# A change to a kernel

A Trainium2 kernel in raw Bass. Each change is traced through the code before it is run; then its result is given, and at the end why.

## The inputs

From the reference program:

~~~python
D_MODEL = 1024
BATCH = 1
SEQ = 512
DEPTH = 2
N_MEM = 256
BLOCK_Q = 128
MIX_WIDTH = D_MODEL
MEM_WIDTH = D_MODEL // 4
MAIN_WIDTH = MIX_WIDTH - MEM_WIDTH
MEM_HEADS = 4
MEM_DIM = MEM_WIDTH // MEM_HEADS
MLA_V = 64
MLA_HEADS = MAIN_WIDTH // MLA_V
MLA_NOPE = 64
MLA_ROPE = 32
MLA_QK = MLA_NOPE + MLA_ROPE
Q_LORA = 384
KV_LORA = 256
ROPE_THETA = 10000.0
MAX_POS_OFFSET = 4096
FOX_DIM = 64
FOX_HEADS = MAIN_WIDTH // FOX_DIM
EPS = 1e-6
N_A = (DEPTH + 1) // 2
N_B = DEPTH // 2
A_IN = Q_LORA + KV_LORA + MLA_ROPE + MEM_WIDTH + MIX_WIDTH
B_IN = 3 * MAIN_WIDTH + FOX_HEADS + MEM_WIDTH + MIX_WIDTH
CHUNK = 64
HGRN_BLOCK = 16
SB_BLOCK = 128
N_EVEN = (DEPTH + 1) // 2
N_ODD = DEPTH // 2
A_HEADS = 4
A_DK = 128
A_DV = 128
A_QK = A_HEADS * A_DK
A_V = A_HEADS * A_DV
B_HEADS = 4
B_HD = 128
B_WIDTH = B_HEADS * B_HD
P_EVEN = 2 * A_QK + 2 * A_V + 3 * B_WIDTH
MIX_EVEN = A_V + B_WIDTH
C_HEADS = 8
C_DQK = 64
C_DV = 128
C_QK = C_HEADS * C_DQK
C_V = C_HEADS * C_DV
def setup_inputs(seed=0):
    out = dict(first_inputs(seed))
    for name, value in second_inputs(seed + 1).items():
        if name != "x":
            out[name + "_2"] = value
    return out
def setup_inputs(seed=0):
    import zlib
    import numpy as np
    out = dict(_drawn_inputs(seed))
    spreads = {}
    factors = {'norm_pre': 2.839,
     'norm_post': 4.898,
     'mem_norm': 8.0,
     'q_norm_a': 6.825,
     'kv_norm_a': 4.431,
     'ada_b_2': 2.892,
     'norm_mix_g_2': 8.0,
     'norm_ffn_g_2': 8.0,
     'hgrn_norm_g_2': 8.0,
     'odd_conv_b_2': 64.0,
     'odd_norm_g_2': 64.0,
     'ffn_conv_b_2': 21.402,
     'final_g_2': 8.195,
     'odd_conv_w_2': 5.505}
    for name, (base, spread) in spreads.items():
        noise = np.random.default_rng([zlib.crc32(name.encode()), seed]).standard_normal(out[name].shape)
        drawn = base * np.exp(spread * noise) if base else spread * noise
        out[name] = jnp.asarray(drawn.astype(out[name].dtype))
    for name, factor in factors.items():
        out[name] = (out[name] * factor).astype(out[name].dtype)
    return out
~~~

## The kernel

This version passes the check below. Parts that the changes do not touch are left out, as marked.

~~~python
from contextlib import ExitStack
import numpy as np
import concourse.bass as bass
from concourse import mybir
P = 128
S = 512
NB = S // P
D = 1024
KT = D // P
M = 256
DEPTH = 2
EPS = 1e-6
HEADS = 12
# ... lines 14 to 16 left out
HD = 64
MAIN = HEADS * HD
# ... lines 19 to 23 left out
GROUP = 32
RING = 3
SPLIT = 2
CHUNK = 256
# ... lines 28 to 38 left out
WIDE = [S - P * j for j in range(NB)]
OFF = [0, 512, 896, 1152]
# ... lines 41 to 85 left out
    before = np.where(t <= s, -1e30, 0.0).astype(np.float32)
    return np.concatenate([c, m.reshape(P, -1), before], axis=1)
def weight_plan(a):
    def k8(name, w, lo, hi):
        v = w.rearrange("(t p) n -> p t n", p=P)
        return [(name, v[:, :, c:min(c + CHUNK, hi)], KT, min(CHUNK, hi - c)) for c in range(lo, hi, CHUNK)]
    plan = []
    ada = [("ada", c[1], KT, CHUNK) for l in range(DEPTH) for c in k8("ada", a["ada_w_2"][l], 0, 6 * D)]
    def add(chunks, behind=()):
        for n, c in enumerate(chunks):
            plan.append(c)
            for _ in range(behind[n] if n < len(behind) else 0):
                plan.append(ada.pop(0))
    for l in range(DEPTH):
        add(k8("mem.v", a["w_mem_kv"][l], M, 2 * M))
    for l in reversed(range(DEPTH)):
        add(k8("mem.k", a["w_mem_kv"][l], 0, M))
    w = a["w_in_a"][0]
    add(k8("in_a.cq", w, 0, 256) + k8("in_a.cq", w, 256, 512) + k8("in_a.kr", w, 512, 672)
        + k8("in_a.qm", w, 672, 928))
    add(k8("in_a.gate", w, 928, 1952))
    q = a["w_q_up_a"][0].rearrange("(t p) (h n) -> p t h n", p=P, n=NOPE + ROPE)
    add([("q_rope", q[:, :, :, NOPE:], 3, HEADS * ROPE), ("q_nope", q[:, :, 0:4, 0:NOPE], 3, 4 * NOPE),
         ("q_nope", q[:, :, 4:HEADS, 0:NOPE], 3, (HEADS - 4) * NOPE)])
    kv = a["w_kv_up_a"][0].rearrange("(t p) (h n) -> p t h n", p=P, n=NOPE + HD)
    add([("kv_up", kv[:, :, :, 0:NOPE], 2, MAIN), ("kv_up", kv[:, :, :, NOPE:NOPE + HD], 2, MAIN)])
    add(k8("out_a", a["w_out"][0], 0, D), (0, 1, 1, 1))
# ... lines 113 to 120 stand in the diff
                          ("vb", 3072, ()), ("ga", 1536, (1, 1))):
        add(k8("even." + name, w, lo, lo + 512), behind)
    add(k8("even_out", a["even_w_out_2"][0], 0, D), (0, 1))
    def ffn(l):
        w = a["ffn_w_in_2"][l]
        v = a["ffn_w_out_2"][l].rearrange("(t p) n -> p t n", p=P)
        for lo, hi in FFN_PARTS:
            pairs = zip(k8(f"ffn{l}.a", w, lo * P, hi * P), k8(f"ffn{l}.g", w, FFN + lo * P, FFN + hi * P))
# ... lines 129 to 136 left out
    add(k8("odd.qk", w, 0, 256) + k8("odd.gates", w, 3008, 3088) + k8("odd.qk", w, 256, 1024) + k8("odd.v", w, 1024, 2048)
# ... lines 138 to 152 left out
def keys(h, i):
# ... lines 154 to 160 left out
        self.eng, self.seen = eng, {}
    def wait_ge(self, sem, value):
        if self.seen.get(sem.name, 0) < value:
            self.eng.wait_ge(sem, value)
            self.seen[sem.name] = value
class Chain:
    def __init__(self, eng, sem):
        self.eng, self.sem, self.n = eng, sem, 0
    def step(self, ins):
        ins.then_inc(self.sem, 1)
# ... lines 171 to 176 left out
def two_block_kernel(nc, a, out):
    plan = weight_plan(a)
# ... lines 179 to 181 left out
    with ExitStack() as ctx:
        def sb(name, shape, dt=F32):
            return ctx.enter_context(nc.sbuf_tensor(name, shape, dt))
        def sem(name):
            return ctx.enter_context(nc.semaphore(name))
# ... lines 187 to 189 left out
        ring = sb("ring", [P, RING, KT * CHUNK])
# ... lines 191 to 211 left out
        wh = sb("wh", [P, SPLIT, KT * CHUNK], F32R)
        wl = sb("wl", [P, SPLIT, KT * CHUNK], F32R)
# ... lines 214 to 239 left out
        cq, ckv = at("cq", 48, 3, S), at("ckv", 54, 2, S)
        cqs, ckvs, kr = pair("cqs", 80, 86, 3, S), pair("ckvs", 92, 96, 2, S), at("kr", 100, S)
        rt, qr = at("rt", 48, 4, S), at("qr", 106, HEADS * ROPE // P, S)
        qf, kf = at("qf", 0, HEADS, S), at("kf", 24, HEADS, S)
        v1 = at("v1", 48, NB, MAIN)
        gate = at("gate", 60, KT, S)
        qm = at("qm", 76, 2, S)
# ... lines 247 to 250 left out
        xb = pair("xb", 80, 96, KT, S)
# ... lines 252 to 292 left out
        landed = [sem(f"chunk_landed{n}") for n in range(RING)]
# ... lines 294 to 298 left out
        wh_ready, wl_ready, w_part = sem("weights_high_part"), sem("weights_low_part"), sem("chunk_part_used")
# ... lines 300 to 304 left out
        nmx_ready, rinv_ready, probs_ready = sem("neg_max_ready"), sem("inverse_sum_ready"), sem("probs_ready")
        last_ready = sem("last_block_ready")
        angle_ready, sin_ready = sem("angle_ready"), sem("sin_ready")
        kr_ready, rope_done, kf_ready = sem("rotary_key_ready"), sem("rope_done"), sem("keys_ready")
# ... lines 309 to 321 left out
        den_squared, ml_var, ml_rs = sem("den_squared"), sem("head_variances"), sem("head_scales")
        dec_exp, dec_masked, dec_arg = sem("decay_exp"), sem("decay_masked"), sem("decay_argument")
# ... lines 324 to 329 stand in the diff
        conv_ready, gelu_ready = sem("conv_ready"), sem("gelu_ready")
        stored, out_normed = sem("stored"), sem("out_normed")
        tiles, index, chunks, rotation = [], {}, [], []
        released, tile_chunk, mark = [], [], {}
        def wait_emptied(eng, key):
            _, owner, nth, _ = tiles[index[key]]
            eng.wait_ge(emptied[owner], nth + 1)
# ... lines 337 to 347 left out
        def _(eng):
# ... lines 349 to 369 left out
            def warm(count, aside=False, n=S):
                if not count:
                    return
                if aside:
                    pe.wait_ge(ssq_taken, counts["hn"])
                elif len(rotation) >= ROT:
                    free(rotation[-ROT])
                b = ssq_bank if aside else banks[len(rotation) % ROT]
                for _ in range(count):
                    eng.matmul(b[:, 0:n], ident, consts[:, 0:n], start=True, stop=True)
# ... lines 380 to 392 left out
            def done(ins):
                ins.then_inc(filled, 1)
            def chunk(stage):
                n = len(chunks)
                name, _, kt, cols = plan[n]
                assert name == stage, (name, stage)
                chunks.append("pe")
                while len(chunks) < len(plan) and plan[len(chunks)][0] == "ada":
                    chunks.append("ada")
                    counts["ada"] += 1
                m = len(released)
                released.append(None)
                pe.wait_ge(wl_ready, m + 1)
                return m, [v[:, m % SPLIT, 0:kt * cols].rearrange("p (t n) -> p t n", t=kt) for v in (wh, wl)]
            def chunk_done(m, part=None):
                released[m] = (filled, len(tiles)) if part is None else (w_part, part)
            def ada_sums(lag):
                while counts["sum"] < counts["ada"] - lag:
                    j = counts["sum"]
                    pe.wait_ge(ada_done, j + 1)
                    taken = sum(j >= n for n in ADA_UNTIL)
                    if taken:
                        pe.wait_ge(mod_ready, taken)
                    for half in range(2):
                        mm = eng.matmul(mod_bank[:, 2 * j + half:2 * j + half + 1],
                                        acc[:, j % ACC, half * P:(half + 1) * P], ones[:, 0:1], start=True, stop=True)
                    mm.then_inc(ada_summed, 1)
                    counts["sum"] += 1
# ... lines 421 to 426 left out
            def features(key, owner, ws, cols, xs, kts, ready, n=S):
                b = bank(key, owner)
                for k in range(kts):
                    pe.wait_ge(xl_ready, SPLIT_AT[ready] + k + 1)
                    mm = three(b[0:cols.stop - cols.start, 0:n], ws, cols, xs, k, slice(0, n), k == 0, k == kts - 1)
                done(mm)
            def tokens(key, owner, ws, cols, xs, kts, blk, ready):
                b = bank(key, owner)
                pe.wait_ge(xl_ready, SPLIT_AT[ready] + kts)
                for k in range(kts):
                    mm = three(b[:, 0:cols.stop - cols.start], ws, cols, xs, k, slice(blk * P, (blk + 1) * P),
                               k == 0, k == kts - 1, swap=True)
                done(mm)
# ... lines 440 to 463 left out
            def ssq_summed():
# ... lines 465 to 467 left out
                counts["sq_sum"] += 3
                pe.wait_ge(sq_added, counts["sq_sum"])
# ... lines 470 to 476 stand in the diff
                    for t, b in enumerate(bs):
# ... lines 478 to 483 stand in the diff
                warm(fill)
                for _ in range(nchunks):
                    m, ws = chunk(stage)
                    cols = ws[0].shape[2]
                    if tok:
                        for b in range(NB):
                            tokens((stage, t, b), owner, ws, slice(0, cols), xs, KT, b, ready)
                        t += 1
                    elif cols == CHUNK:
                        wide([(stage, t), (stage, t + 1)], owner, ws, xs, KT, ready)
                        t += 2
                    else:
                        features((stage, t), owner, ws, slice(0, cols), xs, KT, ready)
                    chunk_done(m)
                    if lag is not None:
                        ada_sums(lag)
# ... lines 500 to 592 left out
            project("in_a.gate", 4, "act", "x_a", xa, lag=1, fill=3)
            m, ws = chunk("q_rope")
            for j in range(3):
                features(("qr", j), "act", ws, slice(j * P, (j + 1) * P), cqs, 3, "cq")
            chunk_done(m)
            h = 0
            for pairs in (2, 4):
                m, ws = chunk("q_nope")
# ... lines 601 to 606 left out
                        done(eng.matmul(b[:, :], rot4, qr[:, h // 2 - 1, :], start=True, stop=True))
                chunk_done(m)
            m, ws = chunk("kv_up")
# ... lines 610 to 622 stand in the diff
                        wait_emptied(pe, ("kT", DEPTH - 1))
                    for g, blocks in enumerate(BLOCKS):
                        b = bank(("s", l, h, g), "act")
                        for i in blocks:
                            kd, n, at_col = (NOPE + ROPE, HD + 2)[l], keys(h, i), column(h, i)
                            first, last = i == blocks[0], i == blocks[-1]
                            if h < HEADS:
# ... lines 630 to 646 left out
                def transposes(h):
                    par = h % 2
                    for g, blocks in enumerate(BLOCKS):
# ... lines 650 to 654 left out
                        for i in blocks:
                            for j in range(keys(h, i) // P):
# ... lines 657 to 660 left out
                def apply(pair, part):
                    heads = (2 * pair, 2 * pair + 1)
                    if part == 0:
                        if pair:
# ... lines 665 to 670 stand in the diff
                    else:
                        opened(("o", l, pair), "dve", ssq_bank)
                    nk = NB if heads[0] < HEADS else 2
                    for j in applied(pair, part):
                        first = j * P if heads[0] < HEADS else 0
                        for h in heads:
                            o = ssq_bank[HD * (h % 2):HD * (h % 2) + HD, first:S]
                            at_col = j * turned(h) + first
                            if h < HEADS:
                                v = v1[:, j, h * HD:(h + 1) * HD]
                            else:
                                v = vm[:, l, j, (h - HEADS) * HD:(h - HEADS + 1) * HD]
# ... lines 683 to 686 left out
                stage, ready = ("out_a", "out_b")[l], ("y_a", "y_b")[l]
                places = {}
                def outputs(c, m, ws, ts, ks):
                    for k in ks:
                        pe.wait_ge(xl_ready, SPLIT_AT[ready] + k + 1)
# ... lines 692 to 698 left out
                                tile_chunk[-1] = m
                                done(mm)
                for h in range(16):
# ... lines 702 to 709 stand in the diff
                first = chunk(stage)
                outputs(0, *first, range(2), range(5))
                transposes(15)
# ... lines 713 to 715 left out
                second = chunk(stage)
                outputs(1, *second, range(1), range(6))
                outputs(0, *first, range(2), range(7, KT))
                chunk_done(first[0])
                ada_sums(1)
                outputs(1, *second, range(1), range(6, KT))
                outputs(1, *second, range(1, 2), range(KT))
                chunk_done(second[0])
                ada_sums(1)
# ... lines 725 to 733 stand in the diff
                    m, ws = chunk(stage)
                    if c < 3:
                        wide([(stage, 2 * c + t) for t in range(2)], "act", ws, ys, KT, ready)
                    else:
                        for t in range(2):
                            features((stage, 2 * c + t), "act", ws, slice(t * P, (t + 1) * P), ys, KT, ready)
                    chunk_done(m)
                    ada_sums(1)
                ssq_summed()
                warm(2)
                norm_spread((post_scaled, KT * (l + 1)))
                warm(1)
                if l == 0:
                    return
                for t in range(KT):
                    ssq(t, KT)
                    warm(int(t < KT - 1), n=S // 2)
                warm(2)
                norm_spread((scaled, KT * (l + 1)))
                warm(3)
            out_first(0)
            m, ws = chunk("in_b.gate")
            wide([("in_b.gate", t) for t in range(2)], "dve", ws, xb, KT, "x_b", behind=lambda k: ssq(k, KT))
            chunk_done(m)
            m, ws = chunk("in_b.f")
            features(("f",), "dve", ws, slice(0, P), xb, KT, "x_b")
            chunk_done(m)
# ... lines 761 to 763 left out
            done(eng.matmul(b[:, 0:NB], var[:, k % 2, :], ident.rearrange("p (g r) -> p g r", r=GROUP)[:, :, 0],
                            start=True, stop=True))
# ... lines 766 to 779 stand in the diff
                project("even." + name, 2, "act", "x_even", xe, lag=1)
            project("even.ia", 2, "act", "x_even", xe, tok=True, lag=1)
            ada_sums(0)
# ... lines 783 to 924 left out
            def out_second(stage, parts, xs, ready, last):
                for c in range(4):
                    bs = [bank(stage + (2 * c + t,), "dve") for t in range(2)]
                    k0 = 0
                    for i in range(parts):
# ... lines 930 to 935 left out
                        for k, t in order:
                            pe.wait_ge(xl_ready, SPLIT_AT[ready] + k0 + k + 1)
# ... lines 938 to 1070 left out
        def transposed(eng, who, l, h, owner):
            for g in (0, 1) if owner == "act" else (2,):
# ... lines 1073 to 1075 left out
                for i in BLOCKS[g]:
# ... lines 1077 to 1081 left out
                    ins = eng.activation(dst, src, ACT.Copy) if owner == "act" else eng.tensor_copy(dst, src)
                ins.then_inc(emptied[owner], 1)
        @block.sync
        def _(eng):
# ... lines 1086 to 1089 left out
            for n, (name, src, kt, cols) in enumerate(plan):
                if n == DEPTH:
                    eng.dma_start(x_tok[:], a["x"][0].rearrange("(b p) d -> p b d", p=P)).then_inc(loaded_x, 16)
                if n >= RING:
                    user = chunks[n - RING]
                    sp.wait_ge({"pe": wl_ready, "ada": ada_done, "mem": mem_low}[user], chunks[:n - RING + 1].count(user))
                dst = ring[:, n % RING, 0:kt * cols].rearrange("p (t n) -> p t n", t=kt)
                if len(src.shape) == 4:
                    for t in range(kt):
                        eng.dma_start(dst[:, t, :].rearrange("p (h n) -> p h n", h=src.shape[2]), src[:, t]
                                      ).then_inc(landed[n % RING], 16)
                    continue
                eng.dma_start(dst, src).then_inc(landed[n % RING], 16)
# ... lines 1103 to 1109 left out
        def _(eng):
# ... lines 1111 to 1114 left out
            pe_at = [n for n, c in enumerate(plan) if c[0] not in ("ada", "mem.v", "mem.k")]
            load_vectors(eng, 0)
            eng.dma_start(bf[0:HEADS, 0:1], a["b_f"].rearrange("a h -> h a")).then_inc(loaded_p, 16)
            eng.dma_start(bf[0:16, 1:2], a["odd_gate_b_2"].rearrange("a h -> h a")).then_inc(loaded_p, 16)
            eng.dma_start(pos_i[:, :], a["positions"][0].partition_broadcast(P)).then_inc(loaded_p, 16)
            def split_weights(upto):
                while used["w"] < min(upto, len(released)):
                    m = used["w"]
                    n = pe_at[m]
                    act.wait_ge(*(released[m - SPLIT] if m >= SPLIT else (filled, mark["mem.v"])))
                    act.wait_ge(landed[n % RING], landing[n])
                    w = plan[n][2] * plan[n][3]
                    h = w // 2 if m in halved else 0
                    eng.activation(wh[:, m % SPLIT, h:w], ring[:, n % RING, h:w], ACT.Copy).then_inc(wh_ready, 1)
                    used["w"] += 1
            def split_half(m):
                n = pe_at[m]
                act.wait_ge(*released[m - SPLIT])
                act.wait_ge(landed[n % RING], landing[n])
                h = plan[n][2] * plan[n][3] // 2
                eng.activation(wh[:, m % SPLIT, 0:h], ring[:, n % RING, 0:h], ACT.Copy).then_inc(wh_half, 1)
                halved.append(m)
            def empty(key, out, func=ACT.Copy, part=None, owner="act", **kw):
                split_weights(tile_chunk[index[key]] + 2)
                b = take(act, key, owner)
                eng.activation(out, b[:, :] if part is None else b[part], func, **kw).then_inc(emptied[owner], 1)
            def high(src, dst, sem_in=None, value=0):
                if sem_in is not None:
# ... lines 1143 to 1170 left out
            def split_memory(n, dst):
                act.wait_ge(landed[n % RING], landing[n])
                eng.activation(dst, ring[:, n % RING, :], ACT.Copy).then_inc(mem_high, 1)
# ... lines 1174 to 1215 left out
            for t in range(5):
                wait_emptied(act, ("cq", t))
                square(cq[:, t, :] if t < 3 else ckv[:, t - 3, :])
# ... lines 1219 to 1222 left out
            for t in range(2):
                high(ckv[:, t, :], ckvs[0][:, t, :], cq_normed, 3 + t + 1)
            eng.activation(cs[:, :], vecs[:, 0:KT], ACT.Silu).then_inc(cs_ready, 1)
            act.wait_ge(const_ready, 2)
            for t in range(KT):
                empty(("in_a.gate", t), gate[:, t, :], ACT.Silu)
            for j in range(3):
                empty(("qr", j), qr[:, j, :])
            for name, dst in (("q", qf), ("k", kf)):
                for h in range(0, HEADS, 2):
                    split_weights(tile_chunk[index[(name, h)]] + 2)
# ... lines 1234 to 1251 stand in the diff
                            for i in blocks:
                                n, c, po = keys(h, i), column(h, i), packed(h, i)
                                ins = eng.activation(probs[:, par, po:po + n], b[:, c:c + n], ACT.Exp,
# ... lines 1255 to 1260 stand in the diff
                        wait_emptied(act, ("o", l, t))
# ... lines 1262 to 1268 stand in the diff
                high(gate[:, KT - 1, :], ys[0][:, KT - 1, :])
                load_roots()
                for t in range(KT):
                    split_weights(tile_chunk[index[(stage, t)]] + 2)
# ... lines 1273 to 1276 left out
                split_weights(tile_chunk[index[(stage, KT - 1)]] + 3)
                root()
                for t in range(KT):
# ... lines 1280 to 1283 left out
                    if l == 0:
                        eng.activation(xb[0][:, t, :], x[:, t, :], ACT.Copy, scale=vec("norm_pre", KT + t)
# ... lines 1286 to 1298 left out
            empty(("token_rs",), token_rs[:, :], part=(slice(0, P), slice(0, NB)))
            def silu(t):
                split_weights(tile_chunk[index[("in_b.gate", t)]] + 2)
                wait_emptied(act, ("in_b.gate", t))
                eng.activation(gate[:, t, :], gate[:, t, :], ACT.Silu).then_inc(silu_done, 1)
            for t in range(2):
                silu(t)
            act.wait_ge(loaded_p, 48)
            split_weights(tile_chunk[index[("f",)]] + 3)
            wait_emptied(act, ("f",))
            eng.activation(frow[0:HEADS, 0, :], frow[0:HEADS, 0, :], ACT.Identity, bias=bf[0:HEADS, 0:1]
                           ).then_inc(f_scaled, 1)
            act.wait_ge(f_scaled, 1)
            log_of(frow[0:HEADS, 0, :], frow[0:HEADS, 1, :], f_log)
            half_bank = (slice(0, P), slice(0, CHUNK))
            wait_emptied(act, ("token_rs",))
            for s in range(3):
# ... lines 1316 to 1332 stand in the diff
                for t in range(KT):
                    used["n"] += 1
# ... lines 1335 to 1341 left out
            for t in range(4):
                empty(("even.qa", t), hq[:, t, :])
            for t in range(4):
                split_weights(tile_chunk[index[("even.fa", t)]] + 2)
# ... lines 1346 to 1450 left out
            for g in range(NB):
                ins = eng.activation(floors[g * GROUP:g * GROUP + 8, :], grow[6][0:8, g * P:(g + 1) * P], ACT.Exp,
                                     scale=-2.0)
            ins.then_inc(floor_rows, 1)
# ... lines 1455 to 1470 left out
            for h in range(ML_HEADS):
# ... lines 1472 to 1474 left out
                for j in range(NB):
                    ins = eng.activation(dec[h % 2][:, OFF[j]:OFF[j] + WIDE[j]], ho[:, h, j * P:S], ACT.Relu,
                                         bias=ngcol[:, j, h:h + 1])
                ins.then_inc(dec_arg, 1)
# ... lines 1479 to 1498 left out
        def _(eng):
# ... lines 1500 to 1503 left out
            def ada_steps(count):
                for _ in range(count):
                    j = used["ada"]
                    n = ada_at[j]
                    w = ring[:, n % RING, :].rearrange("p (t n) -> p t n", t=KT)
                    dve.wait_ge(cs_ready, 1)
                    dve.wait_ge(landed[n % RING], landing[n])
                    if j >= ACC:
                        dve.wait_ge(ada_summed, j - ACC + 1)
                    s = acc[:, j % ACC, :]
                    chain.link(eng.tensor_scalar(s, w[:, 0, :], cs[:, 0:1], None, ALU.mult))
                    for k in range(1, KT):
                        ins = eng.scalar_tensor_tensor(out=s, in0=w[:, k, :], scalar=cs[:, k:k + 1], in1=s,
                                                       op0=ALU.mult, op1=ALU.add)
                        if k < KT - 1:
                            chain.link(ins)
                        else:
                            ins.then_inc(ada_done, 1)
                    used["ada"] += 1
            def add_squares(pair):
                i = used["squares"]
                dve.wait_ge(sq_ready, i + 2)
                if pair == 0:
                    ins = eng.tensor_tensor(sq_sum[:, :], sq[:, i % 2, :], sq[:, (i + 1) % 2, :], ALU.add)
                else:
                    dve.wait_ge(sq_added, used["pairs"])
                    chain.link(eng.tensor_tensor(sq_sum[:, :], sq_sum[:, :], sq[:, i % 2, :], ALU.add))
                    ins = eng.tensor_tensor(sq_sum[:, :], sq_sum[:, :], sq[:, (i + 1) % 2, :], ALU.add)
                ins.then_inc(sq_added, 1)
# ... lines 1533 to 1549 left out
            def scale_by(k, src, dst, gains, ready, n=S):
                rs = root_of(k)
                for t, g in enumerate(gains):
                    eng.scalar_tensor_tensor(out=dst[:, t, 0:n], in0=src[:, t, 0:n], scalar=g, in1=rs[:, 0:n],
                                             op0=ALU.mult, op1=ALU.mult).then_inc(ready, 1)
# ... lines 1555 to 1557 left out
            def low(src, dst, shift=None):
# ... lines 1559 to 1562 left out
                if shift is None:
                    eng.tensor_tensor(lo, src, hi, ALU.subtract).then_inc(xl_ready, 1)
# ... lines 1565 to 1586 left out
            def empty(key, out, part=None):
                b = take(dve, key, "dve")
                eng.tensor_copy(out, b[:, :] if part is None else b[part]).then_inc(emptied["dve"], 1)
# ... lines 1590 to 1595 left out
            def low_memory(n, hi, lo):
                dve.wait_ge(mem_high, n + 1)
                eng.tensor_tensor(lo, ring[:, n % RING, :], hi.bitcast(F32), ALU.subtract).then_inc(mem_low, 1)
# ... lines 1599 to 1645 left out
            lows(ckv, ckvs, 2)
# ... lines 1647 to 1655 left out
            for j in range(3):
                if j == 1:
                    dve.wait_ge(kr_ready, 1)
                if j == 2:
                    dve.wait_ge(rope_done, 4)
                turned_parts(("qrot", j), qr[:, j, :], j % 2, slice(0, P))
                for i in range(P // ROPE):
# ... lines 1663 to 1669 stand in the diff
                        dve.wait_ge(silu_done, KT)
                    else:
                        wait_emptied(dve, ("in_a.gate", KT - 1))
                    eng.tensor_tensor(gate[:, pair, :], b[:, :], gate[:, pair, :], ALU.mult
                                      ).then_inc(emptied["dve"], 1)
                for h in range(16 + 1):
                    par = h % 2
                    if h < 16:
                        scale = (MLA_SCALE, 1.0)[l] if h < HEADS else HD ** -0.5
                        for g, blocks in enumerate(BLOCKS):
                            b = peek(dve, ("s", l, h, g))
                            for i in blocks:
                                c = column(h, i)
                                chain.step(eng.reduce_max(mx[:, par, i:i + 1], b[:, c:c + keys(h, i)], AX_X))
                            chain.settle()
                            group = slice(blocks[0], blocks[-1] + 1)
                            eng.tensor_scalar(nmx[:, par, group], mx[:, par, group], -scale, None, ALU.mult
                                              ).then_inc(nmx_ready, 1)
                        wait_emptied(dve, ("s", l, h, 2))
                        eng.reciprocal(rinv[:, par, :], rsum[:, par, :]).then_inc(rinv_ready, 1)
                        dve.wait_ge(rinv_ready, l * 16 + h + 1)
# ... lines 1691 to 1696 stand in the diff
                        transposed(eng, dve, l, h - 1, "dve")
                    for t in EARLY.get(h, ()):
                        low(gate[:, t, :], (ys[0][:, t, :], ys[1][:, t, :]))
                    if h == 16:
                        transposed(eng, dve, l, h - 1, "dve")
                outputs(KT - 1)
            attention(0)
            def out_first(l):
                low(gate[:, KT - 1, :], (ys[0][:, KT - 1, :], ys[1][:, KT - 1, :]))
                for pair in range(3):
                    ada_steps(1)
# ... lines 1708 to 1725 left out
            def scaled_rows(key, dst, part=slice(0, P), scale=None):
                b = tiles[index[key]][3][part, :]
                if scale is None:
                    return eng.tensor_tensor(dst, b, rows_rs[part, :], ALU.mult)
                return eng.scalar_tensor_tensor(out=dst, in0=b, scalar=scale, in1=rows_rs[part, :], op0=ALU.mult, op1=ALU.mult)
            def empty_scaled(key, dst, part=slice(0, P)):
                take(dve, key, "dve")
                scaled_rows(key, dst, part).then_inc(emptied["dve"], 1)
            wait_emptied(dve, ("rs", 5))
            for t in range(2):
                empty_scaled(("in_b.gate", t), gate[:, t, :])
            empty_scaled(("f",), frow[0:HEADS, 0, :], slice(0, HEADS))
            ada_steps(1)
            def log_sigmoid(z, t, lf, s_log):
                dve.wait_ge(s_log, 1)
                chain.link(eng.scalar_tensor_tensor(out=lf, in0=z, scalar=0.0, in1=t, op0=ALU.min, op1=ALU.subtract))
            wait_emptied(dve, ("f",))
            fr = [frow[0:HEADS, n, :] for n in range(6)]
            log_sigmoid(fr[0], fr[1], fr[2], f_log)
# ... lines 1745 to 1754 stand in the diff
            for name, dst, scale in (("in_b.q", qf, HD ** -0.5), ("in_b.k", kf, 1.0)):
                if dst is kf:
                    dve.wait_ge(frows_moved, 16 * 2 * HEADS)
                for t in range(6):
                    if t % 2 == 0:
                        ada_steps(1)
# ... lines 1761 to 1767 stand in the diff
                cols = slice(24 * n, 24 * n + 24)
                dve.wait_ge(ada_summed, ADA_UNTIL[n])
# ... lines 1770 to 1783 left out
            eng.tensor_tensor(lbt[:, 0, :], lb_in, lb_in, ALU.subtract).then_inc(lb_diff, 1)
# ... lines 1785 to 1855 left out
            def softplus(h):
# ... lines 1857 to 1859 left out
                for j in range(3):
# ... lines 1861 to 1863 left out
                    ins = eng.scalar_tensor_tensor(out=soft[:, c], in0=b[:, 0:n], scalar=0.0, in1=lnb[:, c],
                                                   op0=ALU.max, op1=ALU.add)
                ins.then_inc(soft_ready, 1)
# ... lines 1867 to 1932 left out
            eng.tensor_tensor(gr[4], gr[0], gr[6], ALU.subtract).then_inc(grows_ready, 1)
# ... lines 1934 to 1940 left out
            for t in range(KT):
# ... lines 1942 to 1945 left out
                for k in range(1, 4):
                    ins = eng.scalar_tensor_tensor(out=u, in0=qk_raw[:, t, k:k + S], scalar=wcol(k, t), in1=u,
# ... lines 1948 to 1950 left out
                    else:
                        ins.then_inc(qk_conv, 1)
# ... lines 1953 to 1993 left out
        def _(eng):
            pool = Engine(eng)
            low_done = [0]
            pe_at = [n for n, c in enumerate(plan) if c[0] not in ("ada", "mem.v", "mem.k")]
            def low_weights(upto):
                while low_done[0] < min(upto, len(released)):
                    m = low_done[0]
                    n = pe_at[m]
                    w = plan[n][2] * plan[n][3]
                    h = w // 2 if m in halved else 0
                    if h:
                        pool.wait_ge(wh_half, halved.index(m) + 1)
                        eng.tensor_tensor(wl[:, m % SPLIT, 0:h], ring[:, n % RING, 0:h],
                                          wh[:, m % SPLIT, 0:h].bitcast(F32), ALU.subtract)
                    pool.wait_ge(wh_ready, m + 1)
# ... lines 2009 to 2014 stand in the diff
            eng.dma_start(masks_f[:], a["const_f32"][:, C_COLS:]).then_inc(loaded_masks, 16)
            low_weights(tile_chunk[index[("in_a.gate", KT - 1)]] + 2)
            peek(pool, ("in_a.gate", KT - 1))
            pool.wait_ge(kr_ready, 1)
# ... lines 2019 to 2027 stand in the diff
                        eng.tensor_scalar(w, w, rinv[:, par, i:i + 1], None, ALU.mult).then_inc(probs_ready, 1)
            def residual(l):
# ... lines 2030 to 2032 left out
            attention(0)
            low_weights(tile_chunk[index[("out_a", KT - 1)]] + 3)
            pool.wait_ge(xl_ready, SPLIT_AT["x_b"] + KT)
            for t in (qf, kf):
                eng.dma_start(t[HD:HD + 2, :, :].rearrange("p h s -> p (h s)").rearrange("p (r c) -> p r c", c=P),
                              a["const_f32"][0:2 * HEADS * NB, C_ONE:C_ONE + P].rearrange("(p r) c -> p r c", p=2)
                              ).then_inc(frows_set, 16)
            attention(1)
            low_weights(mark["att1"] + 5)
# ... lines 2042 to 2056 left out
            def triangle(v, op, last):
                for j in range(NB):
                    d = v[:, OFF[j]:OFF[j] + P]
                    ins = eng.affine_select(out=d, in_=d, compare_op=op, fill=0.0, base=0, pattern=[[1, P]],
                                            channel_multiplier=-1)
                ins.then_inc(last, 1)
# ... lines 2063 to 2068 left out
            def zero_pads(first):
                pool.wait_ge(scaled, first)
                for n in range(2):
                    ins = eng.memset(a_raw[n][:, 0:2], 0.0)
                ins.then_inc(pads, 1)
# ... lines 2074 to 2118 left out
~~~

## The check

Each version is built for the chip and then run in the instruction-level simulator with its race detector on. The run must end, and the outputs must be finite and agree with the reference within bounds. A version can fail by a data race, a semaphore race, a deadlock, NaN or inf, wrong values, a read of memory that it has not written, or a refusal by the build. The simulator fills memory that was never written with NaN and refuses most reads of bytes that still belong to an earlier tile. The race detector takes semaphore waits and drains, with what follows from them, as order. Queue order serves between TensorE's matmuls and transposes, except in the row-tile case below; on another engine it does not order a compute instruction's write after an earlier compute instruction's read, whatever the distance. It also counts as data races, when nothing orders them, two engines on one PSUM bank and 32-partition quadrant, reads included; two matmuls from different row tiles of one tiling mode into one bank and quadrant; and two Pool instructions in which different Q7 cores both read or both write the same 16 partitions, the cores being counted from each operand's start partition. A wait on an engine's compute instruction covers its earlier compute instructions. Most reads of SBUF or PSUM bytes last written under another tensor's name are refused, padding included.

## Change 1, to the kernel above

~~~diff
--- before.py
+++ after.py
@@ -113,8 +113,8 @@
     w = a["w_in_b"][0]
     gates = k8("in_b.gate", w, 2572, 3596)
     add(gates[:1] + k8("in_b.f", w, 3 * MAIN, 3 * MAIN + P))
-    add(k8("in_b.v", w, 2 * MAIN, 3 * MAIN) + k8("in_b.qm", w, 2316, 2572) + gates[1:] + k8("in_b.q", w, 0, MAIN)
-        + k8("in_b.k", w, MAIN, 2 * MAIN), 13 * (1,))
+    add(k8("in_b.v", w, 2 * MAIN, 3 * MAIN) + k8("in_b.qm", w, 2316, 2572) + gates[1:3] + k8("in_b.q", w, 0, MAIN)
+        + k8("in_b.k", w, MAIN, 2 * MAIN) + gates[3:], (1, 1, 1, 2) + 8 * (1,))
     add(k8("out_b", a["w_out"][1], 0, D), (0, 1, 1, 1))
     w = a["even_w_in_2"][0]
     for name, lo, behind in (("qa", 0, (0, 1)), ("fa", 512, (1, 1)), ("ia", 1024, (1, 1)), ("qb", 2048, ()), ("kb", 2560, ()),
@@ -324,6 +324,7 @@
         maxima_stored, maxima_spread = sem("gate_maxima_stored"), sem("gate_maxima_spread")
         qk_conv, qk_silu, qk_pads, pads = sem("qk_conv"), sem("qk_ready"), sem("qk_pads"), sem("conv_pads")
         f_scaled, silu_done, rs_kept = sem("forget_rows_biased"), sem("gate_silu"), sem("row_scales_kept")
+        x_read = sem("first_tiles_of_x_read")
         x_shared = sem("residual_added_by_pool")
         post_scaled, mem_normed, cq_normed = sem("post_scaled"), sem("mem_normed"), sem("cq_normed")
         mem_high, mem_low = sem("memory_weights_high"), sem("memory_weights_low")
@@ -470,7 +471,7 @@
                 group_sums(sq_sum, range(NB), True, False).then_inc(sq_used, 1)
                 for t in (KT - 2, KT - 1):
                     ssq(t, KT)
-            def wide(keys, owner, ws, xs, kts, ready, n=S, behind=None):
+            def wide(keys, owner, ws, xs, kts, ready, n=S, behind=None, signal=(None, None)):
                 bs = [bank(key, owner) for key in keys]
                 for k in range(kts):
                     pe.wait_ge(xl_ready, SPLIT_AT[ready] + k + 1)
@@ -478,6 +479,8 @@
                         mm = three(b[:, 0:n], ws, slice(t * P, (t + 1) * P), xs, k, slice(0, n), k == 0, k == kts - 1)
                         if k == kts - 1:
                             done(mm)
+                    if k == signal[0]:
+                        mm.then_inc(signal[1], 1)
                     if behind is not None:
                         behind(k)
             def project(stage, nchunks, owner, ready, xs, tok=False, lag=None, fill=0, t=0):
@@ -610,13 +613,20 @@
             for t in range(6):
                 features(("k", 2 * t), "act", ws, slice(t * P, (t + 1) * P), ckvs, 2, "ckv")
             chunk_done(m)
-            m, ws = chunk("kv_up")
-            for c in range(2):
-                for blk in range(NB):
-                    tokens(("v", c, blk), "act", ws, slice(384 * c, 384 * (c + 1)), ckvs, 2, blk, "ckv")
-            chunk_done(m)
-            mark["att0"] = len(released)
-            def attention(l):
+            def values():
+                m, ws = chunk("kv_up")
+                for c in range(2):
+                    for blk in range(NB):
+                        tokens(("v", c, blk), "act", ws, slice(384 * c, 384 * (c + 1)), ckvs, 2, blk, "ckv")
+                chunk_done(m)
+                mark["att0"] = len(released)
+            def last_gates():
+                m, ws = chunk("in_b.gate")
+                wide([("in_b.gate", t) for t in (6, 7)], "dve", ws, xb, KT, "x_b", signal=(2, x_read))
+                chunk_done(m)
+                ada_sums(1)
+                mark["att1"] = len(released)
+            def attention(l, behind):
                 def scores(h):
                     if h == HEADS:
                         wait_emptied(pe, (("in_a.qm", "in_b.qm")[l], 1))
@@ -665,6 +675,8 @@
                             wait_emptied(pe, ("o", l, pair - 1))
                         else:
                             pe.wait_ge(ssq_taken, counts["hn"])
+                            for c in range(2 if l == 0 else 0):
+                                wait_emptied(pe, ("v", c, NB - 1))
                         for h in heads:
                             for g in range(3):
                                 wait_emptied(pe, ("t", l, h, g))
@@ -702,8 +714,8 @@
                     scores(h)
                     if h >= 3:
                         apply((h - 3) // 2, (h - 3) % 2)
-                    if h == 1:
-                        warm((6, 9)[l], aside=True)
+                    if h == 0:
+                        behind()
                     if h >= 1:
                         transposes(h - 1)
                 apply(6, 1)
@@ -725,9 +737,7 @@
             pe.wait_ge(const_ready, 4)
             pe.wait_ge(kf_ready, 16)
             pe.wait_ge(rope_done, HEADS)
-            for c in range(2):
-                wait_emptied(pe, ("v", c, NB - 1))
-            attention(0)
+            attention(0, values)
             def out_first(l):
                 stage, ready = ("out_a", "out_b")[l], ("y_a", "y_b")[l]
                 for c in range(2, 4):
@@ -766,14 +776,13 @@
             ada_sums(1)
             project("in_b.v", 3, "act", "x_b", xb, tok=True, lag=1)
             project("in_b.qm", 1, "dve", "x_b", xb, lag=1)
-            project("in_b.gate", 3, "dve", "x_b", xb, lag=1, t=2)
+            project("in_b.gate", 2, "dve", "x_b", xb, lag=1, t=2)
             project("in_b.q", 3, "dve", "x_b", xb, lag=1)
             project("in_b.k", 3, "dve", "x_b", xb, lag=1)
-            mark["att1"] = len(released)
             for s in range(3):
                 wait_emptied(pe, ("in_b.v", s, NB - 1))
             pe.wait_ge(frows_moved, 16 * 2 * HEADS)
-            attention(1)
+            attention(1, last_gates)
             out_first(1)
             ada_sums(0)
             for name in ("qa", "fa"):
@@ -1234,18 +1243,21 @@
                     b = take(act, (name, h), "act")
                     eng.activation(dst[0:NOPE, h, :], b[0:NOPE, :], ACT.Copy)
                     eng.activation(dst[0:NOPE, h + 1, :], b[NOPE:P, :], ACT.Copy).then_inc(emptied["act"], 1)
-            act.wait_ge(rope_done, HEADS)
-            for c in range(2):
-                for blk in range(NB):
-                    empty(("v", c, blk), v1[:, blk, 384 * c:384 * (c + 1)], part=(slice(0, P), slice(0, 384)))
-            def attention(l):
-                split_weights(mark[f"att{l}"] + 2)
+            def empty_values():
+                act.wait_ge(rope_done, HEADS)
+                for c in range(2):
+                    for blk in range(NB):
+                        empty(("v", c, blk), v1[:, blk, 384 * c:384 * (c + 1)], part=(slice(0, P), slice(0, 384)))
+            def attention(l, behind):
+                split_weights(mark[f"att{l}"] + 1)
                 for h in range(16 + 1):
                     if h < 16:
                         par = h % 2
                         scale = (MLA_SCALE, 1.0)[l] if h < HEADS else HD ** -0.5
                         for g, blocks in enumerate(BLOCKS):
                             b = take(act, ("s", l, h, g), "act")
+                            if l and h == 0 and g == 0:
+                                act.wait_ge(x_read, 1)
                             act.wait_ge(nmx_ready, (l * 16 + h) * 3 + g + 1)
                             if h >= 2:
                                 peek(act, ("t", l, h - 2, 2))
@@ -1255,6 +1267,9 @@
                                                      bias=nmx[:, par, i:i + 1], scale=scale,
                                                      accum_out=rsum[:, par, i:i + 1])
                             ins.then_inc(emptied["act"], 1)
+                    if h == 0:
+                        behind()
+                        split_weights(mark[f"att{l}"] + 2)
                     if 1 <= h < 16:
                         transposed(eng, act, l, h - 1, "act")
                     for t in EARLY.get(h, ()):
@@ -1262,7 +1277,7 @@
                         high(gate[:, t, :], ys[0][:, t, :])
                     if h == 16:
                         transposed(eng, act, l, h - 1, "act")
-            attention(0)
+            attention(0, empty_values)
             def out_first(l):
                 stage = ("out_a", "out_b")[l]
                 wait_emptied(act, ("o", l, KT - 1))
@@ -1316,17 +1331,20 @@
                 for b in range(NB):
                     empty(("in_b.v", s, b), v1[:, b, CHUNK * s:CHUNK * (s + 1)], part=half_bank,
                           scale=token_rs[:, b:b + 1])
-            for t in range(2, KT):
+            for t in range(2, 6):
                 silu(t)
                 act.wait_ge(frows_set, 32)
                 act.wait_ge(frows_ready, 1)
-                for h in (2 * t - 4, 2 * t - 3):
+                for h in range(3 * t - 6, 3 * t - 3):
                     eng.dma_start(qf[HD:HD + 1, h, :], frow[h:h + 1, 3, :]).then_inc(frows_moved, 16)
                     eng.dma_start(kf[HD + 1:HD + 2, h, :], frow[h:h + 1, 4, :]).then_inc(frows_moved, 16)
             for name in ("in_b.q", "in_b.k"):
                 for t in range(6):
                     split_weights(tile_chunk[index[(name, t)]] + 2)
-            attention(1)
+            def last_silu():
+                for t in range(6, KT):
+                    silu(t)
+            attention(1, last_silu)
             out_first(1)
             def shift(l, part, tmp, dst):
                 act.wait_ge(mod_ready, 1 + 2 * l + part // 3)
@@ -1663,7 +1681,7 @@
                     part = slice(i * ROPE, (i + 1) * ROPE)
                     eng.tensor_tensor(qf[ropes, 4 * j + i, :], rt[part, j % 2, :], rt[part, 2 + j % 2, :], ALU.add
                                       ).then_inc(rope_done, 1)
-            def attention(l):
+            def attention(l, behind=None):
                 def outputs(pair):
                     b = take(dve, ("o", l, pair), "dve")
                     if l:
@@ -1691,6 +1709,8 @@
                         po, n = packed(h, NB - 1), keys(h, NB - 1)
                         w = probs[:, par, po:po + n]
                         eng.tensor_scalar(w, w, rinv[:, par, NB - 1:NB], None, ALU.mult).then_inc(last_ready, 1)
+                    if h == 0 and behind is not None:
+                        behind()
                     if h >= 4 and h % 2 == 0:
                         outputs((h - 4) // 2)
                     if 1 <= h < 16:
@@ -1745,10 +1765,10 @@
             chain.link(eng.memset(fr[5], 1.0))
             chain.link(eng.tensor_tensor_scan(fr[3], fr[5], fr[2], 0.0, ALU.mult, ALU.add))
             eng.tensor_scalar(fr[4], fr[3], -1.0, None, ALU.mult).then_inc(frows_ready, 1)
-            ada_steps(3)
+            ada_steps(4)
             for t in range(2):
                 empty_scaled(("in_b.qm", t), qm[:, t, :])
-            for t in range(2, KT):
+            for t in range(2, 6):
                 if t % 2 == 0:
                     ada_steps(1)
                 empty_scaled(("in_b.gate", t), gate[:, t, :])
@@ -1761,7 +1781,10 @@
                     take(dve, (name, t), "dve")
                     scaled_rows((name, t), dst[0:HD, 2 * t, :], slice(0, HD), scale)
                     scaled_rows((name, t), dst[0:HD, 2 * t + 1, :], slice(HD, P), scale).then_inc(emptied["dve"], 1)
-            attention(1)
+            def empty_last_gates():
+                for t in range(6, KT):
+                    empty_scaled(("in_b.gate", t), gate[:, t, :])
+            attention(1, empty_last_gates)
             out_first(1)
             def modulation(l, half):
                 n = 2 * l + half
@@ -2009,6 +2032,17 @@
                     eng.tensor_tensor(wl[:, m % SPLIT, h:w], ring[:, n % RING, h:w],
                                       wh[:, m % SPLIT, h:w].bitcast(F32), ALU.subtract).then_inc(wl_ready, 1)
                     low_done[0] += 1
+            def low_piece(q):
+                m = low_done[0]
+                n = pe_at[m]
+                w = plan[n][2] * plan[n][3] // 4
+                c = slice(q * w, (q + 1) * w)
+                pool.wait_ge(wh_ready, m + 1)
+                ins = eng.tensor_tensor(wl[:, m % SPLIT, c], ring[:, n % RING, c], wh[:, m % SPLIT, c].bitcast(F32),
+                                        ALU.subtract)
+                if q == 3:
+                    ins.then_inc(wl_ready, 1)
+                    low_done[0] += 1
             load_vectors(eng, 1)
             low_weights(1)
             wait_emptied(pool, ("xT", KT - 1))
@@ -2019,9 +2053,11 @@
             eng.dma_start(kf[ropes, :, :], kr[ropes, :].unsqueeze(1).to_broadcast([ROPE, HEADS, S])
                           ).then_inc(kf_ready, 16)
             def attention(l):
-                low_weights(mark[f"att{l}"] + 2)
+                low_weights(mark[f"att{l}"] + 1)
                 for h in range(16):
                     par = h % 2
+                    if 4 <= h < 8:
+                        low_piece(h - 4)
                     pool.wait_ge(rinv_ready, l * 16 + h + 1)
                     for i in range(NB - 1):
                         w = probs[:, par, packed(h, i):packed(h, i) + keys(h, i)]
~~~

### Trace

1. Hunks in order.
 - Plan: the fourth gate chunk moves behind `in_b.k`; `behind` becomes `(1, 1, 1, 2) + 8 * (1,)`.
 - New semaphore `x_read`; `wide` gains `signal`.
 - PE: `values` and `last_gates` become callbacks run after `scores(0)`; the wait for emptied `v` tiles moves into `apply`; `warm(..., aside=True)` goes.
 - `project("in_b.gate")` has 2 chunks; `mark["att1"]` is set in `last_gates`.
 - ACT: `empty_values` and `last_silu` run after the exps of h=0; weight splits go from `+2` to `+1` then `+2`; row DMAs become three heads per t.
 - DVE: `ada_steps(4)`, gate tiles 6 and 7 emptied after h=0.
 - Pool: `low_piece` at h=4..7.

2. Plan counts. Chunks are v 3, qm 1, gates 2, q 3, k 3, gate 1, so 13. `behind` has 12 entries with sum 3+2+8=13, as before. The order is v0 a1 v1 a2 v2 a3 qm a4 a5 g1 a6 g2 a7 q0 a8 q1 a9 q2 a10 k0 a11 k1 a12 k2 a13 g3 out0 out1. PE consumes q and k before `last_gates`, so `assert name == stage` holds.

3. Does the DVE do enough ada steps? `out_a` has three behind it and `out_first` does three. The step after `("f",)` is a1. Then 4 gives a2..a5, gates 2 give a6, a7, q gives a8..a10, k gives a11..a13. This matters because out1 reuses the ring slot of the chunk three before it, a13. ACT needs out1 inside attention, and a13 is done before the DVE takes k tile 4. Some lines of `out_first` are left out; the printed steps give this count.

4. PE side: after qm, `ada_sums(1)` needs up to a4, available before the DVE takes qm. After g1 it needs a5, already done. After g2 it needs a6, done before gate 4 is taken. After k2 it needs up to a12. `last_gates` adds no ada, so its `ada_sums(1)` does nothing new.

5. Ring loads. a5 follows a3 in its slot. g2 needs a5, q0 needs a6, g3 needs a12, out0 needs k2's low part, out1 needs a13. None needs work later than its own consumer. At the last k tiles `split_weights(tile_chunk + 2)` reaches g3, whose wh slot waits for `released` of k1. This closes.

6. Attention entry, l=1. `mark["att1"]` is g3+1, the same number as formerly. ACT `split_weights(mark+1)` reaches out0, waiting on k2's matmuls, which PE issues before scores. Pool `low_weights(mark+1)` covers g3 and out0. out1 needs `released[g3]` and is split after `last_silu`, by when ACT has waited for both gate tiles. At l=0 out_a0 waits on `kv_up` part one and out_a1 on the values chunk, after `empty_values`. No cycle is found.

7. `x_read` cycle? ACT at l=1, h=0 waits for it before emptying s0 group 0. PE has taken three score banks and then asks for two gate banks before its first gate matmul. With `free(rotation[-ROT])` the second gate bank is the fifth new one. With ROT of at least 5 it frees a `k` tile, already owed by the DVE independently of ACT; with 4 it would wait on s0 and close a cycle. ROT's value is left out. Eight banks less `ssq_bank` and `mod_bank` permit six, so nothing printed shows a cycle.

8. Is the range under `x_read` right? Score widths sum to 512+384+256+128=1280 fp32, 5120 bytes. An xb tile is 2048 bytes, so three tiles hold one parity if `probs` starts where xb does. Its address is left out, but the semaphore name and k==2 agree with that size. `mm` at k=2 is the last matmul of tile 7; the Trainium skill (TensorE page) says matmuls complete in program order, so all reads for k 0..2 are over. h=1 writes the other parity after `silu(7)`, which waits for gate 7 emptied, hence for every xb read. Transposed outputs come after PE `transposes(0)`, later than the gates.

9. l=0 overlap: `ckvs` occupies 92..100 and is read by `values` after scores(0). `cqs` at 80..92 is finished before attention. A 5 KiB parity from 80 ends at 85, so h=0 does not reach 92. h=1 exps follow the v empties in ACT order, with their filled waits. Does h=0 exp lose the `rope_done` wait? PE waits `rope_done, HEADS` before scores, and `take` on the scores carries it. v1 overlays rt at 48, and `empty_values` waits `rope_done` itself.

10. v1 before use: `apply` with pair 0, part 0 and l=0 waits for `("v", c, NB-1)` for both c, before any v1 read. ACT empties blocks in order, so these cover all eight. Removing the aside warm leaves `ssq_taken` waited in the same `apply` branch.

11. Eviction order must match `tiles`. ACT owner order in PE: s0 groups, v tiles, s1, t0; ACT executes exactly that. DVE owner: k tiles, gates 6 and 7, then t0 group 2; `behind` runs at h==0, before `transposed(h-1)` at h=1. The nth counts agree. The DVE waits for s0 group 2 to be emptied before its gate evictions, and ACT reaches `silu(6)` only afterwards, with no opposing wait. `silu_done` totals 2+4+2=8=KT, and `outputs(0)` at h=4 waits for it. `rows_rs` still serves the k tiles just before; no printed write intervenes, though its placement is left out.

12. Row DMAs: t=2..5 give heads 0..2, 3..5, 6..8, 9..11. Twelve heads, 24 DMAs, 16*24=384, equal to `16 * 2 * HEADS`. ACT reaches them after gate 5, which the DVE empties before its k wait.

13. `low_piece`: low_done equals mark+1 at h=4, i.e. out1, 2048 columns, pieces of 512. `wh_ready` m+1 comes after h=0. Even for a halved chunk ACT's full-part increment follows the half. Only q=3 increments `wl_ready`; a wait on it covers the earlier pieces, for PE reads and for SP ring reuse. The slot's previous readers are covered through `released` behind `wh_ready`. All operands are SBUF on Pool from partition 0, which is legal. PE needs `second` only after all heads, and its completion needs only h=7 on Pool, whose probs come independently. The later `low_weights` continues at the next m.

14. Weighing: no printed line yields a certain fault. The riskiest new access is the h=0 exp over the first xb tiles, closed by `act.wait_ge(x_read, 1)` and by gate 7's eviction for h=1. Residual doubt is the unseen ROT and the placements of `probs` and `rows_rs`. The forecast is a pass.

Verdict before the run: it passes the check (chance of passing: 84 in 100).

### Result

The version passed the check.

## Why change 1 passed

A near version failed with a data race:

~~~text
RaceCondition: Single-core race (core 0)
WRITE(probs_84) without proper synchronization with prior op READ(xbh_89) which is PE instruction #2193, but this WRITE is only synchronized with PE instructions through #2186.
Prior Instruction I-2741 :  PE Matmult out=[dt.float32@bank2_set:[[512, 128], [1, 512]]] in=[dt.float32r@xbh_89_set:[[4096, 128], [1, 512]], dt.float32r@wl_set+2048:[[4096, 128], [1, 128]]] start_tensor_calc=False stop_tensor_calc=False tile_size=(128, 128) tile_position=(0, 0) 
[cut]
~~~

From that version to this one:

~~~diff
--- before.py
+++ after.py
@@ -325,4 +325,5 @@
         qk_conv, qk_silu, qk_pads, pads = sem("qk_conv"), sem("qk_ready"), sem("qk_pads"), sem("conv_pads")
         f_scaled, silu_done, rs_kept = sem("forget_rows_biased"), sem("gate_silu"), sem("row_scales_kept")
+        x_read = sem("first_tiles_of_x_read")
         x_shared = sem("residual_added_by_pool")
         post_scaled, mem_normed, cq_normed = sem("post_scaled"), sem("mem_normed"), sem("cq_normed")
@@ -471,5 +472,5 @@
                 for t in (KT - 2, KT - 1):
                     ssq(t, KT)
-            def wide(keys, owner, ws, xs, kts, ready, n=S, behind=None):
+            def wide(keys, owner, ws, xs, kts, ready, n=S, behind=None, signal=(None, None)):
                 bs = [bank(key, owner) for key in keys]
                 for k in range(kts):
@@ -479,4 +480,6 @@
                         if k == kts - 1:
                             done(mm)
+                    if k == signal[0]:
+                        mm.then_inc(signal[1], 1)
                     if behind is not None:
                         behind(k)
@@ -619,5 +622,8 @@
                 mark["att0"] = len(released)
             def last_gates():
-                project("in_b.gate", 1, "dve", "x_b", xb, lag=1, t=6)
+                m, ws = chunk("in_b.gate")
+                wide([("in_b.gate", t) for t in (6, 7)], "dve", ws, xb, KT, "x_b", signal=(2, x_read))
+                chunk_done(m)
+                ada_sums(1)
                 mark["att1"] = len(released)
             def attention(l, behind):
@@ -1251,4 +1257,6 @@
                         for g, blocks in enumerate(BLOCKS):
                             b = take(act, ("s", l, h, g), "act")
+                            if l and h == 0 and g == 0:
+                                act.wait_ge(x_read, 1)
                             act.wait_ge(nmx_ready, (l * 16 + h) * 3 + g + 1)
                             if h >= 2:
~~~

The easiest place to break is the new overlap between the last gate projection and the first softmax. `last_gates` runs on PE behind `scores(0)`, so ACT can write the exps of head 0 while PE still reads `xb`. The failing message shows that `probs` shares bytes with `xbh`.

In the near version ACT was covered only for the score matmuls. `last_gates` used `project`, whose `done(mm)` comes only at the last k. The message orders the write through PE instruction #2186, while the read of `xbh` is #2193. That read takes unshifted `xbh` and the start of slot 1 of `wl`, so it is likely the k = 0 product for gate tile 6.

Here `signal=(2, x_read)` attaches an increment to the last matmul of k = 2, and ACT executes `act.wait_ge(x_read, 1)` before the first exp. Head 0 needs 1280 fp32 values, 5120 bytes, which is 2.5 tiles of 2048 bytes, so tiles 0 to 2 suffice if `probs` starts with `xb`. That placement is not printed. Matmuls complete in program order (the Trainium skill's TensorE page), so the increment covers the earlier reads. Head 1 follows `silu(7)`, which waits for the finished tile 7. The rule is the detector's: a write must be ordered after another engine's prior read of the same bytes, here by a wait.

On a chip. No chip run of this version is shown, and a pass in the simulator leaves that open.

The trace in hindsight. The forecast was right. Step 8 decided it, by matching 5120 bytes to three `xb` tiles and reading the increment at k = 2.

Recounting gives 13 chunks with 13 `ada` chunks behind them, 13 DVE steps, 8 silus, 384 for `frows_moved`, and quarters of 512 columns.

Step 7 rested on the left-out ROT: the result settles that no cycle arose. Steps 8 and 9 guessed where `probs` starts. The near run's message confirms its overlap with `xbh`, and the pass shows that the wait at k = 2 suffices. Step 11's placement of `rows_rs` was left out and caused no failure.

To carry over. When a projection is moved behind the first scores, check whether the softmax output shares bytes with the projection's input. If it does, count how many input tiles the first write covers and find a wait on the last matmul that reads them.
